# Folding the block-1 conv-branch gate projection (the WGB tiles) into the attention-merge loop: weight stream, PSUM placement, ScalarE gating and step schedule

A Trainium2 kernel in raw Bass, reviewed for correctness before it was run.

## The reference

~~~python
import jax, jax.numpy as jnp
from jax import lax
import numpy as np
D_MODEL = 2048
BATCH = 1
SEQ = 512
DEPTH = 1
GLA_HEADS = 4
GLA_KEY_WIDTH = D_MODEL // 2
GLA_VAL_WIDTH = D_MODEL
GLA_DK = GLA_KEY_WIDTH // GLA_HEADS
GLA_DV = GLA_VAL_WIDTH // GLA_HEADS
GLA_GATE_RANK = 16
GLA_GATE_NORMALIZER = 16.0
GLA_CHUNK = 64
CONV_CHANNELS = D_MODEL
CONV_KERNEL = 31
PEER_HEADS = 8
PEER_N_KEYS = 128
PEER_N_EXPERTS = PEER_N_KEYS * PEER_N_KEYS
PEER_DKEY = 256
PEER_HALF = PEER_DKEY // 2
PEER_TOPK = 16
PEER_TOKEN_BLOCK = 128
EPS = 1e-6
IN_SIZES = (GLA_KEY_WIDTH, GLA_KEY_WIDTH, GLA_VAL_WIDTH, GLA_VAL_WIDTH,
            GLA_GATE_RANK, GLA_GATE_RANK, 2 * CONV_CHANNELS, D_MODEL, D_MODEL)
IN_WIDTH = 2 * GLA_KEY_WIDTH + 2 * GLA_VAL_WIDTH + 2 * GLA_GATE_RANK + 2 * CONV_CHANNELS + 2 * D_MODEL
kernel_name = "hybrid_gla_conformer_peer_encoder"
def _rmsnorm(x, g):
    xf = x.astype(jnp.float32)
    y = xf * lax.rsqrt(jnp.mean(xf * xf, axis=-1, keepdims=True) + EPS)
    return (y * g.astype(jnp.float32)).astype(x.dtype)
def _layernorm(x, g, b):
    xf = x.astype(jnp.float32)
    mu = jnp.mean(xf, axis=-1, keepdims=True)
    xc = xf - mu
    y = xc * lax.rsqrt(jnp.mean(xc * xc, axis=-1, keepdims=True) + EPS)
    return (y * g.astype(jnp.float32) + b.astype(jnp.float32)).astype(x.dtype)
def _to_heads(t, n_heads):
    B, S, W = t.shape
    return t.reshape(B, S, n_heads, W // n_heads).transpose(0, 2, 1, 3)
def _gla_scan(q, k, v, log_a, strict):
    B, H, S, dk = q.shape
    dv = v.shape[-1]
    nc = S // GLA_CHUNK
    def chunks(t):
        return jnp.moveaxis(t.reshape(B, H, nc, GLA_CHUNK, t.shape[-1]), 2, 0)
    mask = jnp.tril(jnp.ones((GLA_CHUNK, GLA_CHUNK), bool), -1 if strict else 0)[:, :, None]
    def step(state, inp):
        qc, kc, vc, gc = inp
        b = jnp.cumsum(gc.astype(jnp.float32), axis=2)
        inter = jnp.einsum('bhid,bhde->bhie', qc * jnp.exp(b), state)
        diff = b[:, :, :, None, :] - b[:, :, None, :, :]
        decay = jnp.where(mask, jnp.exp(jnp.where(mask, diff, 0.0)), 0.0)
        scores = jnp.einsum('bhid,bhjd,bhijd->bhij', qc, kc, decay)
        intra = jnp.einsum('bhij,bhje->bhie', scores, vc)
        b_last = b[:, :, -1:, :]
        new_state = (jnp.exp(b_last[:, :, 0, :])[..., None] * state
                     + jnp.einsum('bhjd,bhje->bhde', kc * jnp.exp(b_last - b), vc))
        return new_state, inter + intra
    state0 = jnp.zeros((B, H, dk, dv), jnp.float32)
    _, o = lax.scan(step, state0, (chunks(q), chunks(k), chunks(v), chunks(log_a)))
    return jnp.moveaxis(o, 0, 2).reshape(B, H, S, dv)
def _peer(h, w_q, keys, u_tab, v_tab):
    T, D = h.shape
    def block(hb):
        tb = hb.shape[0]
        q = (hb @ w_q).reshape(tb, PEER_HEADS, 2, PEER_HALF)
        s = jnp.einsum('thcd,hcnd->thcn', q, keys).astype(jnp.float32)
        s_top, i_top = lax.top_k(s, PEER_TOPK)
        cand_s = s_top[:, :, 0, :, None] + s_top[:, :, 1, None, :]
        cand_i = i_top[:, :, 0, :, None] * PEER_N_KEYS + i_top[:, :, 1, None, :]
        cand_s = cand_s.reshape(tb, PEER_HEADS, PEER_TOPK * PEER_TOPK)
        cand_i = cand_i.reshape(tb, PEER_HEADS, PEER_TOPK * PEER_TOPK)
        best_s, best_pos = lax.top_k(cand_s, PEER_TOPK)
        idx = jnp.take_along_axis(cand_i, best_pos, axis=-1)
        gate = jax.nn.softmax(best_s, axis=-1)
        u = jnp.take(u_tab, idx, axis=0)
        act = jax.nn.gelu(jnp.einsum('thkd,td->thk', u, hb).astype(jnp.float32), approximate=False)
        w = (gate * act).astype(hb.dtype)
        return jnp.einsum('thk,thkd->td', w, jnp.take(v_tab, idx, axis=0))
    out = lax.map(block, h.reshape(T // PEER_TOKEN_BLOCK, PEER_TOKEN_BLOCK, D))
    return out.reshape(T, D)
def setup_inputs(seed: int = 0) -> dict:
    key = jax.random.key(seed)
    ks = jax.random.split(key, 24)
    L, D = DEPTH, D_MODEL
    def nrm(k, shape, scale):
        return jax.random.normal(k, shape, jnp.float32) * scale
    return {
        "x": nrm(ks[0], (BATCH, SEQ, D), 1.0),
        "norm1_g": 1.0 + nrm(ks[1], (L, D), 0.02),
        "w_in": nrm(ks[2], (L, D, IN_WIDTH), D ** -0.5),
        "gla_gk_fwd_w": nrm(ks[3], (L, GLA_GATE_RANK, GLA_KEY_WIDTH), GLA_GATE_RANK ** -0.5),
        "gla_gk_fwd_b": nrm(ks[4], (L, GLA_KEY_WIDTH), 0.1),
        "gla_gk_bwd_w": nrm(ks[5], (L, GLA_GATE_RANK, GLA_KEY_WIDTH), GLA_GATE_RANK ** -0.5),
        "gla_gk_bwd_b": nrm(ks[6], (L, GLA_KEY_WIDTH), 0.1),
        "gla_onorm_g": 1.0 + nrm(ks[7], (L, GLA_HEADS, GLA_DV), 0.02),
        "gla_w_o": nrm(ks[8], (L, GLA_VAL_WIDTH, D), GLA_VAL_WIDTH ** -0.5),
        "conv_w": nrm(ks[9], (L, CONV_KERNEL, CONV_CHANNELS), CONV_KERNEL ** -0.5),
        "conv_b": nrm(ks[10], (L, CONV_CHANNELS), 0.01),
        "conv_ln_g": 1.0 + nrm(ks[11], (L, CONV_CHANNELS), 0.02),
        "conv_ln_b": nrm(ks[12], (L, CONV_CHANNELS), 0.01),
        "conv_w_pw2": nrm(ks[13], (L, CONV_CHANNELS, D), CONV_CHANNELS ** -0.5),
        "w_out": nrm(ks[14], (L, D, D), D ** -0.5),
        "norm2_g": 1.0 + nrm(ks[15], (L, D), 0.02),
        "peer_w_q": nrm(ks[16], (L, D, PEER_HEADS * PEER_DKEY), D ** -0.5),
        "peer_keys": nrm(ks[17], (L, PEER_HEADS, 2, PEER_N_KEYS, PEER_HALF), PEER_HALF ** -0.5),
        "peer_u": nrm(ks[18], (L, PEER_N_EXPERTS, D), D ** -0.5),
        "peer_v": nrm(ks[19], (L, PEER_N_EXPERTS, D), PEER_HEADS ** -0.5),
        "final_norm_g": 1.0 + nrm(ks[20], (D,), 0.02),
    }
def reference(x, norm1_g, w_in, gla_gk_fwd_w, gla_gk_fwd_b, gla_gk_bwd_w, gla_gk_bwd_b,
              gla_onorm_g, gla_w_o, conv_w, conv_b, conv_ln_g, conv_ln_b, conv_w_pw2, w_out,
              norm2_g, peer_w_q, peer_keys, peer_u, peer_v, final_norm_g):
    B, S, D = x.shape
    offsets = np.cumsum(IN_SIZES)[:-1].tolist()
    for l in range(DEPTH):
        h = _rmsnorm(x, norm1_g[l])
        proj = h @ w_in[l]
        q, k, v, og, gkf, gkb, glu, ga, gb = jnp.split(proj, offsets, axis=-1)
        qh = _to_heads(q, GLA_HEADS) * (GLA_DK ** -0.5)
        kh = _to_heads(k, GLA_HEADS)
        vh = _to_heads(v, GLA_HEADS)
        log_af = jax.nn.log_sigmoid((gkf @ gla_gk_fwd_w[l] + gla_gk_fwd_b[l]).astype(jnp.float32)) / GLA_GATE_NORMALIZER
        log_ab = jax.nn.log_sigmoid((gkb @ gla_gk_bwd_w[l] + gla_gk_bwd_b[l]).astype(jnp.float32)) / GLA_GATE_NORMALIZER
        o_f = _gla_scan(qh, kh, vh, _to_heads(log_af, GLA_HEADS), False)
        flip = lambda t: jnp.flip(t, axis=2)
        o_b = flip(_gla_scan(flip(qh), flip(kh), flip(vh), flip(_to_heads(log_ab, GLA_HEADS)), True))
        o = (o_f + o_b).transpose(0, 2, 1, 3)
        o = _rmsnorm(o, gla_onorm_g[l])
        o = (o * jax.nn.silu(og.reshape(B, S, GLA_HEADS, GLA_DV))).reshape(B, S, GLA_VAL_WIDTH).astype(x.dtype)
        y_a = o @ gla_w_o[l]
        a_in, a_gate = jnp.split(glu, 2, axis=-1)
        u = a_in * jax.nn.sigmoid(a_gate)
        u = lax.conv_general_dilated(u, conv_w[l][:, None, :], window_strides=(1,),
                                     padding=[(CONV_KERNEL // 2, CONV_KERNEL // 2)],
                                     dimension_numbers=('NWC', 'WIO', 'NWC'),
                                     feature_group_count=CONV_CHANNELS) + conv_b[l]
        u = jax.nn.silu(_layernorm(u, conv_ln_g[l], conv_ln_b[l]))
        y_b = u @ conv_w_pw2[l]
        merged = jax.nn.sigmoid(ga) * y_a + jax.nn.sigmoid(gb) * y_b
        x = x + merged @ w_out[l]
        h2 = _rmsnorm(x, norm2_g[l]).reshape(B * S, D)
        x = x + _peer(h2, peer_w_q[l], peer_keys[l], peer_u[l], peer_v[l]).reshape(B, S, D)
    return _rmsnorm(x, final_norm_g)
_drawn_inputs = setup_inputs
def setup_inputs(seed=0):
    import zlib
    import numpy as np
    out = dict(_drawn_inputs(seed))
    spreads = {}
    factors = {'gla_gk_fwd_b': 3.084,
     'gla_gk_bwd_b': 3.06,
     'gla_onorm_g': 46.358,
     'conv_b': 4.042,
     'conv_ln_g': 40.974,
     'conv_ln_b': 80.518,
     'final_norm_g': 23.715,
     'norm2_g': 15.858}
    for name, (base, spread) in spreads.items():
        noise = np.random.default_rng([zlib.crc32(name.encode()), seed]).standard_normal(out[name].shape)
        drawn = base * np.exp(spread * noise) if base else spread * noise
        out[name] = __import__('jax').numpy.asarray(drawn.astype(out[name].dtype))
    for name, factor in factors.items():
        out[name] = (out[name] * factor).astype(out[name].dtype)
    return out
~~~

## The kernel before

This version passed the check below.

Parts that the change does not touch are left out, as marked.

~~~python
import concourse.bass as bass
from concourse import mybir
from contextlib import ExitStack
import numpy as np
P = 128
F32 = mybir.dt.float32
U32 = mybir.dt.uint32
I32 = mybir.dt.int32
ALU = mybir.AluOpType
ACT = mybir.ActivationFunctionType
AX = mybir.AxisListType
D = 2048
T = 512
KT = D // P
NB = T // P
HEADS = 4
DK = 256
DV = 512
MT = DK // P
RANK = 16
TAPS = 31
PAD = TAPS // 2
EPS = 1e-6
PH = 8
NK = 128
TOP = 16
REF = P // 2
CLAMP = 16.0 * 80.0
LOW = -3.0e38
WQ, WK, WOG, WGLU, WGATE, WGA, WGB = 0, 8, 16, 32, 48, 64, 80
OV, OOG, OGK = 2048, 4096, 6144
R_N1, R_CB, R_LG, R_LB, R_CW = 0, 1, 2, 3, 4
R_GK = R_CW + TAPS
ROWS = R_GK + 1
T1 = T - P
T2 = T - 2 * P
NB2 = NB - 2
GL = P + PAD
KEEP = P - PAD
TN = T1 - PAD
TILE = 2048
RING = 4
QUART = KT // 4
HEAD_TILES = 8
SB_GLU0 = HEADS * HEAD_TILES
SB_OG0 = SB_GLU0 + 32
SB_MA0 = SB_OG0 + 16
SB_MB0 = SB_MA0 + 32
SB_OUT0 = SB_MB0 + 32
SB_WQ0 = SB_OUT0 + 16
SB_GLU1 = SB_WQ0 + 2 * PH
SB_OG1 = SB_GLU1 + 4
SB_MA1 = SB_OG1 + 32
SB_MA1_LAST = SB_MA1 + 36
SB_GB1 = SB_MA1_LAST + 8
SB_PW1 = SB_GB1 + 16
SB_OUT1 = SB_PW1 + 16
SB_WQ1 = SB_OUT1 + 16
SB_MA2 = SB_WQ1 + 2 * PH
SB_MB2 = SB_MA2 + 32
SB_OUT2 = SB_MB2 + 32
SB_WQ2 = SB_OUT2 + 16
UNITS = NB * PH
SIDE = 3 * PH
STEPS = 2 * PH * TOP
SLOTS = 4
TURN_AT = (4, 14, 25, 36, 46, 55, 64, 73, 81)
OG_AT = (4, 7)
IT_AT = (2, 5)
X1_AT = 80
GB_AT = 79
XC_AT, SQUARE_AT = 84, 85
RSTD_AT, ROOT_AT, RECIP_AT = 89, 89, 90
SCALE1_AT, SILU1_AT = 91, 91
PW_AT = 95
SCALE2_AT, SILU2_AT = 96, 97
RES1_AT = (103, 105, 107, 109)
NORM1_AT = 110
QUERY1_AT = 115
FIND_AT = 5
EARLY = {0: 3, 1: 4, 2: 5, 3: 6}
M2_AT, M2_EVERY = P + 4, 5
X2_AT = P + 46
RES2_AT = (P + 85, P + 89, P + 93, P + 97)
NORM2_AT = P + 98
QUERY2_AT = P + 109
SUMS_FROM = P + 106
COPY_AT = 11
CLOSE_AT, LAST_CLOSE_AT = 0, 1
EXP_AT = 11
GATE_OUT_AT = 12
SCORES_AT = 13
SUMS_AT, ROOTS_AT, SCALE_AT = 9, 12, 14
QUERY_FROM, QUERY_STEP = 4, 4
class Chain:
    def __init__(self, eng, sem):
        self.eng, self.sem, self.n = eng, sem, 0
    def enter(self):
        self.start = self.n
    def leave(self):
        self.wait()
        self.eng.sem_inc(self.sem, self.start - self.n)
# ... lines 103 to 114 left out
def hybrid_block(nc, x, x_t, col_rows, w_in, w_v, w_ga, w_gb, w_gk, gk_f_w, gk_b_w, onorm_g, w_o, w_oq, w_pw2, w_pwq, w_out, norm2_g, w_q,
                 keys, uv_tab, final_g, out):
    def piece(w, at):
        return w[bass.ds(at, 1)].rearrange("a p f -> p (a f)")
    ctx = ExitStack()
    with ctx:
        def sb(name, shape, dt=F32):
            return ctx.enter_context(nc.sbuf_tensor(name, shape, dt))
        def sem(name):
            return ctx.enter_context(nc.semaphore(name))
# ... lines 125 to 136 left out
        YB = KT * T
        YB = KT * T
        RU, MG = YB, YB + 2 * SLOTS * D
        SG = MG + 4096
# ... lines 141 to 149 left out
        ones_d = gate_all[:, PH:2 * PH, :].rearrange("p u k -> p (u k)")
        hT = view(arena_h, 0, KT, T)
        h2T = view(arena_h, 0, KT, T)
        oT = view(arena_o, 0, KT, T)
        x2 = view(arena_o, 0, KT, T)
        cv = view(arena_c, 0, KT, T)
# ... lines 156 to 226 left out
        qh0 = view(arena_c, MG, 2, P)
        def topk_work(at, n, **more):
            w, o = {}, at
            for name, shape, kind in (
# ... lines 231 to 247 left out
        REST = PH - 1
# ... lines 249 to 271 left out
        HAD = 16 * STEPS // SLOTS
# ... lines 273 to 284 left out
        ps = [ctx.enter_context(nc.psum_tensor(f"bank{n}", [P, 512], F32)) for n in range(8)]
# ... lines 286 to 335 left out
        og0 = dict(mm=sem("og0_mm"), sig=sem("og0_sig"), used=sem("og0_used"))
        og1 = dict(mm=sem("og1_mm"), sig=sem("og1_sig"), used=sem("og1_used"))
        ln0, ln1 = ({what: sem(f"ln{n}_{what}")
                     for what in ("sum", "xc", "sq", "ms", "root", "scaled", "act")}
# ... lines 340 to 395 left out
        def reached(m, first, count):
            at = m * NB * NB + first
            return reach[:, at:at + (count - 1) * (NB + 1) + 1:NB + 1, :]
        def reach_flat(m, first, count):
            at = m * NB * NB + first
            return reach[:, at:at + count, :].rearrange("p b t -> p (b t)")
        def o_bank(c):
            return ps[(4, 5, 0, 1)[c]]
        @block.sync
        def _(sp):
            for c in range(4):
                sp.dma_start(hT[:, 4 * c:4 * c + 4, :], x_t[:, 4 * c:4 * c + 4, :]).then_inc(x_in[c], 16)
            def load(n, i, per, src):
                hold(sp, w_used, i * per + (n + 1), sp_passed)
                sp.dma_start(slot_all(n), src).then_inc(w_in_slot[n % RING], 16)
            def loads(n, i, per, w, at, count):
                for m in range(count):
                    load(n + m, i, per, piece(w, at + m))
            with sp.Fori(0, HEADS) as h:
                loads(0, h, HEAD_TILES, w_in, h * 2 + WQ, 2)
                loads(2, h, HEAD_TILES, w_in, h * 2 + WK, 2)
                loads(4, h, HEAD_TILES, w_v, h * 4, 4)
            def pair_loads(first, w_gate, o_gate, w_val, o_val):
                with sp.Fori(0, KT // 2) as i:
                    loads(first, i, 4, w_gate, i * 2 + o_gate, 2)
                    loads(first + 2, i, 4, w_val, i * 2 + o_val, 2)
            def row_loads(first, w, o):
                with sp.Fori(0, KT // 4) as i:
                    loads(first, i, 4, w, i * 4 + o, 4)
            pair_loads(SB_GLU0, w_in, WGATE, w_in, WGLU)
            row_loads(SB_OG0, w_in, WOG)
            def group_loads(first, w_gate, w_val):
                with sp.Fori(0, KT // 4) as i:
                    loads(first, i, 8, w_gate, i * 4, 4)
                    loads(first + 4, i, 8, w_val, i * 4, 4)
            group_loads(SB_MA0, w_ga, w_oq)
            group_loads(SB_MB0, w_gb, w_pwq)
            row_loads(SB_OUT0, w_out, 0)
            row_loads(SB_WQ0, w_q, 0)
            loads(SB_GLU1, 0, 4, w_in, WGATE, 2)
            loads(SB_GLU1 + 2, 0, 4, w_in, WGLU, 2)
            with sp.Fori(0, 4) as j:
                loads(SB_OG1, j, 8, w_in, j * 4 + WOG, 4)
                loads(SB_OG1 + 4, j, 8, w_in, j * 2 + (WGATE + 2), 2)
                loads(SB_OG1 + 6, j, 8, w_in, j * 2 + (WGLU + 2), 2)
            with sp.Fori(0, 3) as j:
                for a in range(2):
                    loads(SB_MA1 + 4 * a, j, 12, w_in, j * 4 + (WGA + 2 * a), 2)
                    loads(SB_MA1 + 4 * a + 2, j, 12, w_o, j * 4 + 2 * a, 2)
                loads(SB_MA1 + 8, j, 12, w_in, j * 2 + (WGATE + 10), 2)
                loads(SB_MA1 + 10, j, 12, w_in, j * 2 + (WGLU + 10), 2)
            for a in range(2):
                loads(SB_MA1_LAST + 4 * a, 0, 8, w_in, WGA + 12 + 2 * a, 2)
                loads(SB_MA1_LAST + 4 * a + 2, 0, 8, w_o, 12 + 2 * a, 2)
            row_loads(SB_GB1, w_in, WGB)
            row_loads(SB_PW1, w_pw2, 0)
            row_loads(SB_OUT1, w_out, 0)
            row_loads(SB_WQ1, w_q, 0)
            pair_loads(SB_MA2, w_in, WGA, w_o, 0)
            pair_loads(SB_MB2, w_in, WGB, w_pw2, 0)
            row_loads(SB_OUT2, w_out, 0)
            row_loads(SB_WQ2, w_q, 0)
            for b in range(NB - 1):
                sp.wait_ge(fin_y, b + 1)
                sp.dma_start(by_tile(out_d[b]), block_of(x2, b)).then_inc(out_done, 16)
            for half in range(2):
                part = slice(half * (D // 2), (half + 1) * (D // 2))
                sp.wait_ge(fin_y, NB + half)
                sp.dma_start(out_d[NB - 1][:, part], y_last[:, part]).then_inc(out_done, 16)
            sp.wait_ge(out_done, 16 * (NB + 1))
        @block.gpsimd
        def _(pool):
            G = nc.gpsimd
            G.memset(ident[:], 0.0).then_inc(const_step, 1)
            pool.wait_ge(const_step, 1)
            G.affine_select(out=ident[:], in_=ident[:], compare_op=ALU.not_equal, fill=1.0, base=0,
                            pattern=[[-1, P]], channel_multiplier=1).then_inc(consts, 1)
            G.memset(ones_d, 1.0 / D).then_inc(consts, 1)
            G.memset(later, 1.0).then_inc(const_step, 1)
# ... lines 475 to 483 left out
            for U in range(2 * PH):
                pool.wait_ge(idx_ready, U + 1)
                for k in range(TOP):
                    n = U * TOP + k
                    at = bass.IndirectOffsetOnAxis(ap=idx_cur[:, U % 2, k:k + 1], axis=0)
                    pool.wait_ge(row_used, n + 1)
                    pool.indirect_dma_start(out=slot_of(n), out_offset=None, in_=uv_tab, in_offset=at)\
                        .then_inc(landed(n)[0], 16)
            def pair_gathers(idx_sem, idx, idx_first, first):
                with pool.Fori(0, PH // 2) as i:
                    for m in range(2):
                        hold(pool, idx_sem, i * 2 + (idx_first + m + 1), pool_passed)
                        for k in range(TOP):
                            n = m * TOP + k
                            at = bass.IndirectOffsetOnAxis(ap=idx[:, m, k:k + 1], axis=0)
                            hold(pool, uv_used, i * 2 * TOP + (first + n + 1), pool_passed)
                            s = n % SLOTS
                            pool.indirect_dma_start(out=uv_row[s], out_offset=None, in_=uv_tab, in_offset=at)\
                                .then_inc(uv_ready[s], 16)
            pair_gathers(idx_ready, idx_cur, 2 * PH, 0)
            pair_gathers(idx2_ready, idx_cur2, 0, PH * TOP)
        @block.scalar
        def _(act):
            A = nc.scalar.activation
            act.dma_start(cols[:], col_rows).then_inc(cols_in, 16)
            act.dma_start(wgk, w_gk).then_inc(wgk_in, 16)
            for c in range(4):
                act.wait_ge(x_in[c], 16)
                A(sq_x[:, 4 * c:4 * c + 2, :], hT[:, 4 * c:4 * c + 2, :], ACT.Square).then_inc(n1_sq, 1)
            act.wait_ge(n1_ms, 1)
            A(rstd_x, rstd_x, ACT.Sqrt).then_inc(n1_root, 1)
# ... lines 515 to 519 left out
            with act.Fori(0, HEADS) as h:
# ... lines 521 to 547 left out
                def ot_out(c):
                    act.wait_ge(ot_tr, h * 4 + (c + 1))
                    A(oT[:, bass.ds(h * 4, 4), c * P:c * P + P],
                      ps[6 + c % 2][:].rearrange("p (m t) -> p m t", t=P), ACT.Copy).then_inc(ot_ev, 1)
                for c in range(NB):
# ... lines 553 to 560 left out
                ot_out(NB - 1)
            def two(bank, w):
                return ps[bank][:, 0:2 * w].rearrange("p (m t) -> p m t", t=w)
            def gates0(name, dst, w, base=0):
                p = pair[name]
                with act.Fori(0, KT // 4) as i:
                    for m in range(2):
                        act.wait_ge(p["gate"], i * 2 + (base + m + 1))
                        act.wait_ge(p["use"], i * 2 + (base + m + 1))
                        A(dst[:, m], two(4 + 2 * m, w), ACT.Sigmoid).then_inc(p["sig"], 1)
            gates0("glu0", sig0, GL)
            act.dma_start(gbc2, norm2_g.broadcast_to([P, D])).then_inc(gbc_in, 16)
            act.dma_start(keysT, keys.rearrange("p (h n) -> p h n", n=NK)).then_inc(keys_in, 16)
            def og0_silu(n):
                act.wait_ge(og0["mm"], n + 1)
                A(ps[n][:, 0:2 * P], ps[n][:, 0:2 * P], ACT.Silu).then_inc(og0["sig"], 1)
            def group_gate0(n):
                p = pair["m0"]
                act.wait_ge(p["gate"], n + 1)
                act.wait_ge(p["use"], n + 1)
                A(sigm0[:, n % 2, :], ps[4 + 2 * (n % 2)][:], ACT.Sigmoid).then_inc(p["sig"], 1)
            for n in range(8):
                og0_silu(n)
# ... lines 584 to 588 left out
            A(root0, rstd0, ACT.Sqrt).then_inc(ln0["root"], 1)
            def ln_out(ln, t, lo, hi):
                A(cv[:, t, lo:hi], cv[:, t, lo:hi], ACT.Silu, bias=cols[:, t, R_LB:R_LB + 1],
                  scale=cols[:, t, R_LG:R_LG + 1]).then_inc(ln["act"], 1)
            for t in range(KT):
# ... lines 594 to 647 left out
            def glu1_gates(j):
                p = pair["glu1"]
                for m in range(2):
                    act.wait_ge(p["gate"], 2 * j + m + 1)
                    act.wait_ge(p["use"], 2 * j + m + 1)
                    A(sig1[:, m, 0:TN], ps[m][:, 0:TN], ACT.Sigmoid).then_inc(p["sig"], 1)
            def first_taps(j):
                act.wait_ge(pair["glu1"]["use"], 2 * j + 4)
                for m in range(2):
                    t = 2 * j + m
                    A(cv[:, t, P:T], upad1[:, m, 0:T1], ACT.Identity, bias=cols[:, t, R_CB:R_CB + 1],
                      scale=cols[:, t, R_CW:R_CW + 1]).then_inc(tap1, 1)
            def og1_silu(j, s):
                for m in range(2):
                    act.wait_ge(og1["mm"], 4 * j + 2 * s + m + 1)
                    bank = ps[4 + 2 * s + m][:, 0:T1]
                    A(bank, bank, ACT.Silu).then_inc(og1["sig"], 1)
            def ma1_gates(q):
                p = pair["ma1"]
                act.wait_ge(p["gate"], q + 1)
                act.wait_ge(p["use"], q + 2)
                A(sigm1, two(6 - 2 * (q % 2), P), ACT.Sigmoid).then_inc(p["sig"], 1)
            def mb1_gates(n):
                p = pair["mb1"]
                act.wait_ge(p["gate"], n + 1)
                A(sgb1[:, 2 * n:2 * n + 2, :], two(4 + n % 4, P), ACT.Sigmoid).then_inc(p["sig"], 1)
            def gates2(n):
                p = pair["m2"]
                act.wait_ge(p["gate"], n + 1)
                act.wait_ge(p["use"], n + 2)
                A(sigm2, two(4 + 2 * (n % 2), T2), ACT.Sigmoid).then_inc(p["sig"], 1)
            def beside(s):
                for j in range(8):
                    r = s - TURN_AT[j]
                    if r == -1:
                        glu1_gates(j)
                    if r == 0:
                        first_taps(j)
                    if j < 4 and r + 1 in OG_AT:
                        og1_silu(j, OG_AT.index(r + 1))
                    if j >= 4 and r + 1 in IT_AT:
                        ma1_gates(2 * (j - 4) + IT_AT.index(r + 1))
                if s == X1_AT:
                    act.wait_ge(pair["ma1"]["use"], 2 + 8)
                    act.dma_start(block_of(x2, 1), by_tile(x_d[1])).then_inc(x_in[1], 16)
                if 0 <= s - GB_AT < 4:
                    mb1_gates(s - GB_AT)
                if 0 <= s - SQUARE_AT < 4:
                    for t in range(4 * (s - SQUARE_AT), 4 * (s - SQUARE_AT) + 4):
                        act.wait_ge(ln1["xc"], t // 2 + 1)
                        if t >= 2:
                            act.wait_ge(ln1["sq_used"], t - 1)
                        A(sqr1[:, t % 2, :], cv[:, t, P:T], ACT.Square).then_inc(ln1["sq"], 1)
                if 0 <= s - (SQUARE_AT + 1) < 4:
                    mb1_gates(4 + s - (SQUARE_AT + 1))
                if s == ROOT_AT:
                    act.wait_ge(ln1["ms"], 1)
                    A(rstd1, rstd1, ACT.Sqrt).then_inc(ln1["root"], 1)
                if 0 <= s - SILU1_AT < 2:
                    for t in range(8 * (s - SILU1_AT), 8 * (s - SILU1_AT) + 8):
                        act.wait_ge(ln1["scaled"], t // 4 + 1)
                        ln_out(ln1, t, P, 2 * P)
                if 0 <= s - SILU2_AT < 8:
                    for t in range(2 * (s - SILU2_AT), 2 * (s - SILU2_AT) + 2):
                        act.wait_ge(ln1["scaled"], 4 + t // 2 + 1)
                        ln_out(ln1, t, 2 * P, T)
                if s == PW_AT + 9:
                    act.wait_ge(pair["mb1"]["use"], 2 + 8)
                    act.dma_start(gbc2, norm2_g.broadcast_to([P, D])).then_inc(gbc_in, 16)
                if s == NORM1_AT:
                    act.wait_ge(out1["free"], 2 + 4)
                    norm2_sum(1, junk_h)
                if s == NORM1_AT + 1:
                    norm2_root(1)
                if s == NORM1_AT + 3:
                    norm2_out(1)
                if 0 <= s - QUERY1_AT < 2 * PH and (s - QUERY1_AT) % 2 == 0:
                    h = (s - QUERY1_AT) // 2
                    queries_out(PH + h, h % 2, 1, qh1)
# ... lines 727 to 770 left out
            with act.Fori(2 * PH, 3 * PH - 2) as U:
# ... lines 772 to 779 left out
                unit_on_diag(U, head_beside)
            unit_on_diag(3 * PH - 2, lambda k: exponentials(3 * PH - 1, 1, work_2) if k == EXP_AT else None)
            unit_on_diag(3 * PH - 1, lambda k: None)
            def final_sums(blocks):
                for b in blocks:
# ... lines 785 to 822 left out
        def _(dve):
            V = nc.vector
# ... lines 825 to 844 left out
            dve.wait_ge(n1_mm, 1)
            V.tensor_scalar(rstd_x, ps[0][:], EPS, None, ALU.add).then_inc(n1_ms, 1)
            dve.wait_ge(n1_root, 1)
            chain.step(V.reciprocal(rstd_x, rstd_x))
# ... lines 849 to 854 left out
            with dve.Fori(0, HEADS) as h:
# ... lines 856 to 913 left out
                chain.leave()
            def by_two(bank, w):
                return ps[bank][:, 0:2 * w].rearrange("p (m t) -> p m t", t=w)
            chain.step(V.memset(upad0, 0.0))
            p = pair["glu0"]
            with dve.Fori(0, KT // 4) as i:
                chain.enter()
                for m in range(2):
                    dve.wait_ge(p["val"], i * 2 + (m + 1))
                    dve.wait_ge(p["sig"], i * 2 + (m + 1))
                    V.tensor_tensor(upad0[:, :, PAD:PAD + GL], by_two(5 + 2 * m, GL), sig0[:, m], ALU.mult)\
                        .then_inc(p["use"], 1)
# ... lines 926 to 946 left out
            def og0_scale(n):
                dve.wait_ge(og0["sig"], n + 1)
                dst = oT[:, 2 * n:2 * n + 2, 0:P]
                V.tensor_tensor(dst, by_two(n, P), dst, ALU.mult).then_inc(og0["used"], 1)
# ... lines 951 to 955 left out
            def merge0(n):
                p = pair["m0"]
                dve.wait_ge(p["val"], n + 1)
                dve.wait_ge(p["sig"], n + 1)
                V.tensor_tensor(tmp0 if n >= 4 else mg0[:, n, :], ps[5 + 2 * (n % 2)][:], sigm0[:, n % 2, :], ALU.mult)\
                    .then_inc(p["use"], 1)
# ... lines 962 to 976 left out
            dve.wait_ge(ln0["sum"], 2)
            V.tensor_scalar(rstd0, ps[1][:, 0:P], EPS, None, ALU.add).then_inc(ln0["ms"], 1)
            dve.wait_ge(ln0["root"], 1)
            V.reciprocal(rstd0, root0).then_inc(ln0["ms"], 1)
# ... lines 981 to 1097 left out
            def glu1_take(j):
# ... lines 1099 to 1103 left out
                for m in range(2):
                    dve.wait_ge(p["val"], 2 * j + m + 1)
                    dve.wait_ge(p["sig"], 2 * j + m + 1)
                    V.tensor_tensor(upad1[:, m, 2 * PAD:PAD + T1], ps[2 + m][:, 0:TN], sig1[:, m, 0:TN], ALU.mult)\
                        .then_inc(p["use"], 1)
# ... lines 1109 to 1124 left out
            def og1_scale(j, s):
                for m in range(2):
                    t = 4 * j + 2 * s + m
                    dve.wait_ge(og1["sig"], t + 1)
                    V.tensor_tensor(oT[:, t, P:T], ps[4 + 2 * s + m][:, 0:T1], oT[:, t, P:T], ALU.mult)\
                        .then_inc(og1["used"], 1)
            def ma1_merge(q):
                p = pair["ma1"]
                dve.wait_ge(p["val"], q + 1)
                dve.wait_ge(p["sig"], q + 1)
                V.tensor_tensor(mgT1[:, 2 * q:2 * q + 2, :], by_two(7 - 2 * (q % 2), P), sigm1, ALU.mult)\
                    .then_inc(p["use"], 1)
            def mb1_merge(n):
                p = pair["mb1"]
                dst = mgT1[:, 2 * n:2 * n + 2, :]
                dve.wait_ge(p["val"], n + 1)
                if n == 0:
                    dve.wait_ge(p["sig"], 8)
                else:
                    dve.wait_ge(mg1_done, n)
# ... lines 1145 to 1148 left out
            def merge2(n):
                p = pair["m2"]
                dst = mgT2[:, 2 * (n % 8):2 * (n % 8) + 2, :]
                dve.wait_ge(p["val"], n + 1)
                dve.wait_ge(p["sig"], n + 1)
                val = by_two(5 + 2 * (n % 2), T2)
                if n < 8:
                    V.tensor_tensor(dst, val, sigm2, ALU.mult).then_inc(p["use"], 1)
                else:
                    chain.step(V.tensor_tensor(sigm2, val, sigm2, ALU.mult))
                    V.tensor_tensor(dst, sigm2, dst, ALU.add).then_inc(p["use"], 1)
            def beside(s):
# ... lines 1161 to 1175 left out
                if s == RSTD_AT:
                    dve.wait_ge(ln1["sq_used"], KT)
                    V.tensor_scalar(rstd1, ps[1][:, 0:T1], EPS, None, ALU.add).then_inc(ln1["ms"], 1)
                if s == RECIP_AT:
                    dve.wait_ge(ln1["root"], 1)
# ... lines 1181 to 1241 left out
            for U in range(2 * PH):
# ... lines 1243 to 1246 left out
                for k in range(TOP):
# ... lines 1248 to 1260 left out
                    if s < SUMS_FROM and not takes:
                        add_row(s)
            def add_sums(b, bank, free):
                for q in range(4):
                    dst = x2[:, 4 * q:4 * q + 4, b * P:b * P + P]
# ... lines 1266 to 1352 left out
        def _(pe):
            M = nc.tensor.matmul
            def transposes(banks_first, n_banks, src, done, ready):
                for g in range(n_banks):
# ... lines 1357 to 1360 left out
                    last.then_inc(done, 1)
            def tile_ready(n, i=None, per=0):
                if i is None:
                    pe.wait_ge(w_in_slot[n % RING], 16 * (n // RING + 1))
                else:
                    pe.wait_ge(w_in_slot[n % RING], i * (16 // RING * per) + 16 * (n // RING + 1))
            pe.sem_inc(w_used, RING - 1)
            pe.wait_ge(consts, 2)
# ... lines 1369 to 1374 left out
            for k in range(KT):
                pe.wait_ge(n1_done, k + 1)
                last = M(ps[6][0:32 + RANK, :], wgk[:, k, :], hT[:, k, :], start=k == 0, stop=k == KT - 1)
            last.then_inc(glow_mm, 1)
            def project(slot, act_in, bank, lo=0, hi=T, at=0):
                for k in range(KT):
                    last = M(ps[bank][:, at:at + hi - lo], w_tile(slot)[:, k, :], act_in[:, k, lo:hi],
                             start=k == 0, stop=k == KT - 1)
                    if k == 0:
                        last.then_inc(w_used, 1)
                return last
            def scores(h, j):
                def part(bank, lo, hi, d, moving):
                    for m in range(MT):
                        last = M(ps[bank][:, lo:hi], km[:, d, m, j * P:j * P + P], moving(m),
                                 start=m == 0, stop=m == MT - 1)
                    return last
# ... lines 1392 to 1404 left out
            for h in range(HEADS):
                for n in range(2 * MT):
                    tile_ready(n, h, HEAD_TILES)
                    project(n, hT, n).then_inc(q_mm, 1)
                    if h and n == 0:
                        heads_out(h - 1, NB - 1)
# ... lines 1411 to 1419 left out
                for s in range(4):
                    tile_ready(4 + s, h, HEAD_TILES)
                    for k in range(QUART):
                        kk = s * QUART + k
                        for b in range(NB):
                            last = M(ps[b][:], hT[:, kk, b * P:b * P + P], w_quart(s)[:, k, :],
                                     start=kk == 0, stop=kk == KT - 1)
                            if k == 0 and b == 0:
                                last.then_inc(w_used, 1)
                            if kk == KT - 1:
                                last.then_inc(v_mm, 1)
                pe.wait_ge(z_qk, h * 4 + 4)
                pe.wait_ge(z_reach, h * 4 + 4)
                for j in range(NB):
                    scores(h, j)
                for c in range(NB):
                    for j in range(NB):
                        if c == 0:
                            pe.wait_ge(sc_done, h * 4 + (j + 1))
                        last = M(o_bank(c)[:], pair_w[:, j, c * P:c * P + P], v_tok[:, j, :],
                                 start=j == 0, stop=j == NB - 1)
                    last.then_inc(o_mm, 1)
                    if c:
                        heads_out(h, c - 1)
            heads_out(HEADS - 1, NB - 1)
            pe.wait_ge(ot_ev, HEADS * 4)
            def two_tiles(first, i, per, act_in, bank, lo, hi):
                for m in range(2):
                    tile_ready(first + m, i, per)
                    last = project(first + m, act_in, bank, lo, hi, m * (hi - lo))
                return last
            def pairs(name, first, val_in, lo, hi, base=0):
                p = pair[name]
                with pe.Fori(0, KT // 4) as i:
                    for m in range(2):
                        pe.wait_ge(p["use"], i * 2 + (base + m + 1))
                        two_tiles(first + 4 * m, i, 8, hT, 4 + 2 * m, lo, hi).then_inc(p["gate"], 1)
                        two_tiles(first + 4 * m + 2, i, 8, val_in, 5 + 2 * m, lo, hi).then_inc(p["val"], 1)
            pairs("glu0", SB_GLU0, hT, 0, GL)
            for n in range(8):
                if n == 4:
                    pe.wait_ge(pair["glu0"]["use"], 2 + 8)
                two_tiles(SB_OG0 + 2 * n, None, 0, hT, n, 0, P).then_inc(og0["mm"], 1)
            pe.wait_ge(og0["used"], 1)
            pe.wait_ge(ln0["added"], 1)
            M(ps[0][:, 0:P], ones_d, sq0[:, 0, :], start=True, stop=True).then_inc(ln0["sum"], 1)
            def columns(first, i, per, tokens, bank):
                for s in range(4):
                    tile_ready(first + s, i, per)
                    for k in range(QUART):
                        kk = s * QUART + k
                        last = M(ps[bank][:], tokens[:, kk, 0:P], w_quart(s)[:, k, :],
                                 start=kk == 0, stop=kk == KT - 1)
                        if k == 0:
                            last.then_inc(w_used, 1)
                return last
            def groups0(first, val_in, base):
                p = pair["m0"]
                for n in range(4):
                    m = n % 2
                    pe.wait_ge(p["use"], base + n + 1)
                    columns(first + 8 * n, None, 0, hT, 4 + 2 * m).then_inc(p["gate"], 1)
                    columns(first + 8 * n + 4, None, 0, val_in, 5 + 2 * m).then_inc(p["val"], 1)
                    if base + n == 0:
                        pe.wait_ge(ln0["added"], 2)
                        M(ps[1][:, 0:P], ones_d, sq0[:, 0, :], start=True, stop=True).then_inc(ln0["sum"], 1)
            pe.wait_ge(og0["used"], 8)
            groups0(SB_MA0, oT, 0)
            pe.wait_ge(ln0["act"], KT)
            groups0(SB_MB0, cv, 4)
# ... lines 1490 to 1494 left out
            for g in range(4):
                merged_turn(g)
            def project_out(i, first, lhs, nb, bank0, out, ready=None):
                for g in range(2):
                    for s in range(4):
# ... lines 1500 to 1521 left out
            def head_scores(hg, m, nb, qh):
                for c in range(2):
# ... lines 1524 to 1528 left out
                    last.then_inc(s_mm, 1)
            def query(hg, first, i, per, m, act_in, lo, nb, qh):
                for c in range(2):
                    tile_ready(first + c, i, per)
                    project(first + c, act_in, 4 * m + c, lo, lo + nb * P).then_inc(pq_mm, 1)
                head_scores(hg, m, nb, qh)
            norm2_turn(0)
            pe.wait_ge(n2_ev, 4)
            pe.wait_ge(keys_in, 16)
            with pe.Fori(0, PH // 2) as i:
                for m in range(2):
                    query(i * 2 + m, SB_WQ0 + 2 * m, i, 4, m, h2T, 0, 1, qh0)
            pe.wait_ge(s_ev, 2 * PH)
            def glu1(first, i, per, before, j):
                p = pair["glu1"]
                for m in range(2):
                    pe.wait_ge(p["use"], j * 2 + (2 * before + m + 1))
                    tile_ready(first + m, i, per)
                    project(first + m, hT, m, P + PAD, T).then_inc(p["gate"], 1)
                for m in range(2):
                    tile_ready(first + 2 + m, i, per)
                    project(first + 2 + m, hT, 2 + m, P + PAD, T).then_inc(p["val"], 1)
            def ma1(first, i, per, a, count):
                p = pair["ma1"]
                pe.wait_ge(p["use"], count)
                two_tiles(first, i, per, hT, 6 - 2 * a, P, 2 * P).then_inc(p["gate"], 1)
                two_tiles(first + 2, i, per, oT, 7 - 2 * a, P, 2 * P).then_inc(p["val"], 1)
            glu1(SB_GLU1, 0, 4, 0, 0)
            with pe.Fori(0, 4) as j:
                for n in range(4):
                    pe.wait_ge(og1["used"], j * 4 + (n + 1))
                    tile_ready(SB_OG1 + n, j, 8)
                    project(SB_OG1 + n, hT, 4 + n, P, T).then_inc(og1["mm"], 1)
                glu1(SB_OG1 + 4, j, 8, 1, j)
            pe.wait_ge(og1["used"], 4 + KT)
            with pe.Fori(0, 3) as j:
                for a in range(2):
                    ma1(SB_MA1 + 4 * a, j, 12, a, j * 2 + (a + 1))
                glu1(SB_MA1 + 8, j, 12, 5, j)
            for a in range(2):
                ma1(SB_MA1_LAST + 4 * a, 0, 8, a, 6 + a + 1)
            def mb1_gate(n):
                if n >= 4:
                    pe.wait_ge(pair["mb1"]["sig"], n - 3)
                two_tiles(SB_GB1 + 2 * n, None, 0, hT, 4 + n % 4, P, 2 * P).then_inc(pair["mb1"]["gate"], 1)
            pe.wait_ge(pair["ma1"]["use"], 2 + 8)
            for n in range(4):
                mb1_gate(n)
            pe.wait_ge(pair["glu1"]["use"], 2 + KT)
            pe.wait_ge(cv1_done, KT)
            for t in range(KT):
                last = M(ps[0][:, 0:T1], ones_d, cv[:, t, P:T], start=t == 0, stop=t == KT - 1)
            last.then_inc(ln1["sum"], 1)
            for n in range(4):
                for t in range(4 * n, 4 * n + 4):
                    pe.wait_ge(ln1["sq"], t + 1)
                    M(ps[1][:, 0:T1], ones_d, sqr1[:, t % 2, :], start=t == 0, stop=t == KT - 1)\
                        .then_inc(ln1["sq_used"], 1)
                mb1_gate(4 + n)
            pe.wait_ge(ln1["act"], KT)
            with pe.Fori(0, KT // 4) as i:
                for m in range(2):
                    pe.wait_ge(pair["mb1"]["use"], i * 2 + (m + 1))
                    two_tiles(SB_PW1 + 2 * m, i, 4, cv, 2 + m, P, 2 * P).then_inc(pair["mb1"]["val"], 1)
            pe.wait_ge(mg1_done, 8)
            pe.wait_ge(pair["mb1"]["sig"], 8)
            with pe.Fori(0, 2) as i:
                project_out(i, SB_OUT1, lambda kk, b: mgT1[:, kk, :], 1, 4, out1)
            norm2_turn(1)
            pe.wait_ge(n2_ev, 8)
            with pe.Fori(0, PH // 2) as i:
                for m in range(2):
                    query(i * 2 + (PH + m), SB_WQ1 + 2 * m, i, 4, m, h2T, P, 1, qh1)
            pe.wait_ge(s_ev, 4 * PH)
            pairs("m2", SB_MA2, oT, 2 * P, T)
            pe.wait_ge(pair["m2"]["use"], 2 + 8)
            pe.wait_ge(ln1["act"], 2 * KT)
            pairs("m2", SB_MB2, cv, 2 * P, T, 8)
            pe.wait_ge(pair["m2"]["use"], 2 + 16)
            with pe.Fori(0, 2) as i:
                project_out(i, SB_OUT2, lambda kk, b: mgT2[:, kk, b * P:b * P + P], NB2, 0, out2)
            for b in range(2, NB):
                norm2_turn(b)
            pe.wait_ge(n2_ev, 16)
            for c in range(2):
                tile_ready(SB_WQ2 + c, 0, 4)
                project(SB_WQ2 + c, h2T2, c, 0, T2).then_inc(pq_mm, 1)
            pe.wait_ge(row_used, SUMS_FROM + SLOTS)
            for s in range(SUMS_FROM, STEPS):
# ... lines 1618 to 1681 left out
_INS = ["x", "x_t", "col_rows", "w_in", "w_v", "w_ga", "w_gb", "w_gk", "gla_gk_fwd_w", "gla_gk_bwd_w", "gla_onorm_g",
# ... lines 1683 to 1689 left out
def laid_out(inputs):
    w_in = inputs["w_in"][0]
    out = dict(inputs)
    out["w_in"] = in_tiles(np.concatenate([w_in[:, :OV], w_in[:, OOG:OGK], w_in[:, OGK + 2 * RANK:]], axis=1))
# ... lines 1694 to 1712 left out
def kernel(**inputs):
# ... lines 1714 to 1720 left out
    for name in _INS:
        a = np.ascontiguousarray(inputs[name])
        arrays["in_" + name] = a
        args.append(nc.dram_tensor("in_" + name, a.shape, mb.dt.from_np(a.dtype), kind="ExternalInput").ap())
    out = nc.dram_tensor("out_0", (1, T, D), mb.dt.float32, kind="ExternalOutput").ap()
# ... lines 1726 to 1729 left out
~~~

## The change

The block-1 gates for the conv branch were a separate run of sixteen weight tiles after the attention merge. This version streams those tiles two at a time beside the matching `WGA` and `w_o` tiles, so the loads and matmuls spread over the earlier turns. Each gate pair goes into the unused upper half of the PSUM bank that already holds the attention gates, and ScalarE takes its sigmoid into `sgb1` just before `ma1_gates`. The step constants are re-spaced to even out the turns and bring the layernorm and output projection closer together.

~~~diff
--- before.py
+++ after.py
@@ -50,11 +50,10 @@
 SB_WQ0 = SB_OUT0 + 16
 SB_GLU1 = SB_WQ0 + 2 * PH
 SB_OG1 = SB_GLU1 + 4
 SB_MA1 = SB_OG1 + 32
-SB_MA1_LAST = SB_MA1 + 36
-SB_GB1 = SB_MA1_LAST + 8
-SB_PW1 = SB_GB1 + 16
+SB_MA1_LAST = SB_MA1 + 48
+SB_PW1 = SB_MA1_LAST + 12
 SB_OUT1 = SB_PW1 + 16
 SB_WQ1 = SB_OUT1 + 16
 SB_MA2 = SB_WQ1 + 2 * PH
 SB_MB2 = SB_MA2 + 32
@@ -63,20 +62,19 @@
 UNITS = NB * PH
 SIDE = 3 * PH
 STEPS = 2 * PH * TOP
 SLOTS = 4
-TURN_AT = (4, 14, 25, 36, 46, 55, 64, 73, 81)
+TURN_AT = (4, 14, 24, 35, 45, 55, 65, 76, 86)
 OG_AT = (4, 7)
-IT_AT = (2, 5)
-X1_AT = 80
-GB_AT = 79
-XC_AT, SQUARE_AT = 84, 85
-RSTD_AT, ROOT_AT, RECIP_AT = 89, 89, 90
-SCALE1_AT, SILU1_AT = 91, 91
-PW_AT = 95
-SCALE2_AT, SILU2_AT = 96, 97
-RES1_AT = (103, 105, 107, 109)
-NORM1_AT = 110
+IT_AT = (3, 6)
+X1_AT = 84
+XC_AT, SQUARE_AT = 87, 88
+RSTD_AT, ROOT_AT, RECIP_AT = 92, 92, 93
+SCALE1_AT, SILU1_AT = 94, 94
+PW_AT = 96
+SCALE2_AT, SILU2_AT = 97, 98
+RES1_AT = (104, 106, 108, 110)
+NORM1_AT = 111
 QUERY1_AT = 115
 FIND_AT = 5
 EARLY = {0: 3, 1: 4, 2: 5, 3: 6}
 M2_AT, M2_EVERY = P + 4, 5
@@ -439,16 +437,17 @@
                 loads(SB_OG1 + 4, j, 8, w_in, j * 2 + (WGATE + 2), 2)
                 loads(SB_OG1 + 6, j, 8, w_in, j * 2 + (WGLU + 2), 2)
             with sp.Fori(0, 3) as j:
                 for a in range(2):
-                    loads(SB_MA1 + 4 * a, j, 12, w_in, j * 4 + (WGA + 2 * a), 2)
-                    loads(SB_MA1 + 4 * a + 2, j, 12, w_o, j * 4 + 2 * a, 2)
-                loads(SB_MA1 + 8, j, 12, w_in, j * 2 + (WGATE + 10), 2)
-                loads(SB_MA1 + 10, j, 12, w_in, j * 2 + (WGLU + 10), 2)
+                    loads(SB_MA1 + 6 * a, j, 16, w_in, j * 4 + (WGB + 2 * a), 2)
+                    loads(SB_MA1 + 6 * a + 2, j, 16, w_in, j * 4 + (WGA + 2 * a), 2)
+                    loads(SB_MA1 + 6 * a + 4, j, 16, w_o, j * 4 + 2 * a, 2)
+                loads(SB_MA1 + 12, j, 16, w_in, j * 2 + (WGATE + 10), 2)
+                loads(SB_MA1 + 14, j, 16, w_in, j * 2 + (WGLU + 10), 2)
             for a in range(2):
-                loads(SB_MA1_LAST + 4 * a, 0, 8, w_in, WGA + 12 + 2 * a, 2)
-                loads(SB_MA1_LAST + 4 * a + 2, 0, 8, w_o, 12 + 2 * a, 2)
-            row_loads(SB_GB1, w_in, WGB)
+                loads(SB_MA1_LAST + 6 * a, 0, 12, w_in, WGB + 12 + 2 * a, 2)
+                loads(SB_MA1_LAST + 6 * a + 2, 0, 12, w_in, WGA + 12 + 2 * a, 2)
+                loads(SB_MA1_LAST + 6 * a + 4, 0, 12, w_o, 12 + 2 * a, 2)
             row_loads(SB_PW1, w_pw2, 0)
             row_loads(SB_OUT1, w_out, 0)
             row_loads(SB_WQ1, w_q, 0)
             pair_loads(SB_MA2, w_in, WGA, w_o, 0)
@@ -669,9 +668,10 @@
                 A(sigm1, two(6 - 2 * (q % 2), P), ACT.Sigmoid).then_inc(p["sig"], 1)
             def mb1_gates(n):
                 p = pair["mb1"]
                 act.wait_ge(p["gate"], n + 1)
-                A(sgb1[:, 2 * n:2 * n + 2, :], two(4 + n % 4, P), ACT.Sigmoid).then_inc(p["sig"], 1)
+                gates = ps[6 - 2 * (n % 2)][:, 2 * P:4 * P].rearrange("p (m t) -> p m t", t=P)
+                A(sgb1[:, 2 * n:2 * n + 2, :], gates, ACT.Sigmoid).then_inc(p["sig"], 1)
             def gates2(n):
                 p = pair["m2"]
                 act.wait_ge(p["gate"], n + 1)
                 act.wait_ge(p["use"], n + 2)
@@ -685,22 +685,19 @@
                         first_taps(j)
                     if j < 4 and r + 1 in OG_AT:
                         og1_silu(j, OG_AT.index(r + 1))
                     if j >= 4 and r + 1 in IT_AT:
+                        mb1_gates(2 * (j - 4) + IT_AT.index(r + 1))
                         ma1_gates(2 * (j - 4) + IT_AT.index(r + 1))
                 if s == X1_AT:
                     act.wait_ge(pair["ma1"]["use"], 2 + 8)
                     act.dma_start(block_of(x2, 1), by_tile(x_d[1])).then_inc(x_in[1], 16)
-                if 0 <= s - GB_AT < 4:
-                    mb1_gates(s - GB_AT)
                 if 0 <= s - SQUARE_AT < 4:
                     for t in range(4 * (s - SQUARE_AT), 4 * (s - SQUARE_AT) + 4):
                         act.wait_ge(ln1["xc"], t // 2 + 1)
                         if t >= 2:
                             act.wait_ge(ln1["sq_used"], t - 1)
                         A(sqr1[:, t % 2, :], cv[:, t, P:T], ACT.Square).then_inc(ln1["sq"], 1)
-                if 0 <= s - (SQUARE_AT + 1) < 4:
-                    mb1_gates(4 + s - (SQUARE_AT + 1))
                 if s == ROOT_AT:
                     act.wait_ge(ln1["ms"], 1)
                     A(rstd1, rstd1, ACT.Sqrt).then_inc(ln1["root"], 1)
                 if 0 <= s - SILU1_AT < 2:
@@ -1442,12 +1439,12 @@
                     if c:
                         heads_out(h, c - 1)
             heads_out(HEADS - 1, NB - 1)
             pe.wait_ge(ot_ev, HEADS * 4)
-            def two_tiles(first, i, per, act_in, bank, lo, hi):
+            def two_tiles(first, i, per, act_in, bank, lo, hi, at=0):
                 for m in range(2):
                     tile_ready(first + m, i, per)
-                    last = project(first + m, act_in, bank, lo, hi, m * (hi - lo))
+                    last = project(first + m, act_in, bank, lo, hi, at + m * (hi - lo))
                 return last
             def pairs(name, first, val_in, lo, hi, base=0):
                 p = pair[name]
                 with pe.Fori(0, KT // 4) as i:
@@ -1550,10 +1547,11 @@
                     project(first + 2 + m, hT, 2 + m, P + PAD, T).then_inc(p["val"], 1)
             def ma1(first, i, per, a, count):
                 p = pair["ma1"]
                 pe.wait_ge(p["use"], count)
-                two_tiles(first, i, per, hT, 6 - 2 * a, P, 2 * P).then_inc(p["gate"], 1)
-                two_tiles(first + 2, i, per, oT, 7 - 2 * a, P, 2 * P).then_inc(p["val"], 1)
+                two_tiles(first, i, per, hT, 6 - 2 * a, P, 2 * P, 2 * P).then_inc(pair["mb1"]["gate"], 1)
+                two_tiles(first + 2, i, per, hT, 6 - 2 * a, P, 2 * P).then_inc(p["gate"], 1)
+                two_tiles(first + 4, i, per, oT, 7 - 2 * a, P, 2 * P).then_inc(p["val"], 1)
             glu1(SB_GLU1, 0, 4, 0, 0)
             with pe.Fori(0, 4) as j:
                 for n in range(4):
                     pe.wait_ge(og1["used"], j * 4 + (n + 1))
@@ -1562,19 +1560,13 @@
                 glu1(SB_OG1 + 4, j, 8, 1, j)
             pe.wait_ge(og1["used"], 4 + KT)
             with pe.Fori(0, 3) as j:
                 for a in range(2):
-                    ma1(SB_MA1 + 4 * a, j, 12, a, j * 2 + (a + 1))
-                glu1(SB_MA1 + 8, j, 12, 5, j)
+                    ma1(SB_MA1 + 6 * a, j, 16, a, j * 2 + (a + 1))
+                glu1(SB_MA1 + 12, j, 16, 5, j)
             for a in range(2):
-                ma1(SB_MA1_LAST + 4 * a, 0, 8, a, 6 + a + 1)
-            def mb1_gate(n):
-                if n >= 4:
-                    pe.wait_ge(pair["mb1"]["sig"], n - 3)
-                two_tiles(SB_GB1 + 2 * n, None, 0, hT, 4 + n % 4, P, 2 * P).then_inc(pair["mb1"]["gate"], 1)
+                ma1(SB_MA1_LAST + 6 * a, 0, 12, a, 6 + a + 1)
             pe.wait_ge(pair["ma1"]["use"], 2 + 8)
-            for n in range(4):
-                mb1_gate(n)
             pe.wait_ge(pair["glu1"]["use"], 2 + KT)
             pe.wait_ge(cv1_done, KT)
             for t in range(KT):
                 last = M(ps[0][:, 0:T1], ones_d, cv[:, t, P:T], start=t == 0, stop=t == KT - 1)
@@ -1583,9 +1575,8 @@
                 for t in range(4 * n, 4 * n + 4):
                     pe.wait_ge(ln1["sq"], t + 1)
                     M(ps[1][:, 0:T1], ones_d, sqr1[:, t % 2, :], start=t == 0, stop=t == KT - 1)\
                         .then_inc(ln1["sq_used"], 1)
-                mb1_gate(4 + n)
             pe.wait_ge(ln1["act"], KT)
             with pe.Fori(0, KT // 4) as i:
                 for m in range(2):
                     pe.wait_ge(pair["mb1"]["use"], i * 2 + (m + 1))
~~~

## The check

The check is the build for the chip, then a run in the instruction-level simulator with its race detector on. The run must end, and the outputs must be finite and agree with the reference within bounds. The ways it can end:

A. it passes
B. a data race: two accesses to the same memory (SBUF, PSUM or DRAM) that nothing orders, a PSUM bank conflict among them
C. a semaphore race: a wait that different increments can meet, or an increment or clear that is not ordered with a wait and can change what the wait sees
D. deadlock or hang: instructions wait on each other for ever, whether the build finds the cycle, the simulator stops, or the run times out
E. NaN or inf turns up in an output or on the way
F. wrong values: finite, but they differ from the reference by more than the check allows
G. a read of memory that was never written or still holds another tile's data, or an access out of bounds
H. the build refuses the kernel: no space, an operand or instruction that the hardware rules do not allow, or a check of the builder such as low-precision accumulation
I. the chip stops the program with an error

## The review, before the run

**Weight stream.** `SB_MA1` is 212, a multiple of `RING`. Three trips of 16 tiles give `SB_MA1_LAST` = 260, and 12 more give `SB_PW1` = 272, the same end as the old 36 + 8 + 16. With `per` 16, `tile_ready` adds 64 per trip, which is four loads of 16 per slot. SP and PE use the same order in each trip: GB, GA and `w_o` at offsets 0/2/4 and 6/8/10, then the glu tiles at 12 and 14. The WGB indices run over j*4 + 2a for j = 0..2, then 12 + 2a, so all sixteen are covered once. Safe.

**Counts.** `pair["mb1"]["gate"]` gets 3*2 + 2 = 8 increments. `mb1_gates(n)` waits for n + 1 with n = 0..7. The `mb1` `sig` total is still 8, as `mb1_merge(0)` and PE's wait before `project_out` require. Safe.

**PSUM shape and accumulation.** `at + m * (hi - lo)` gives columns 256–383 and 384–511, inside one 512-column bank. Each group finishes before the next `start` in that bank, so clearing the written-bits of a finished group costs nothing. Safe.

**Reuse two items later.** Bank 6 or 4 is rewritten at q + 2 after `pe.wait_ge(p["use"], count)`, so merge q has finished. Merge q waits for `ma1_gates(q)`, which ScalarE issues after `mb1_gates(q)`. In-order ScalarE completion closes this.

**The same bank within one item.** This place deserves the least trust. `ma1` first runs `two_tiles(first, i, per, hT, 6 - 2 * a, P, 2 * P, 2 * P).then_inc(pair["mb1"]["gate"], 1)`. With no wait on ScalarE it then runs `two_tiles(first + 2, i, per, hT, 6 - 2 * a, P, 2 * P)`. Both write bank `6 - 2 * a`, the first in columns 256–511 and the second in columns 0–255.

ScalarE's `mb1_gates(n)` waits only for `act.wait_ge(p["gate"], n + 1)`, where `p` is `pair["mb1"]`. That count arrives when the upper half is done. From then on ScalarE may read columns 256–511 while PE makes its 32 matmul writes to columns 0–255. No semaphore orders that read with those writes in either direction. The wait on `ma1` `gate` comes one instruction later, in `ma1_gates`.

For q = 0: PE raises `mb1` gate to 1 and starts `WGA` tile 0 in bank 6. If ScalarE is already waiting at step 47, it starts its Sigmoid on bank 6 at once. The pattern occurs eight times, alternating banks 6 and 4.

Bytes are disjoint, but the bank and all four quadrants are shared. The Trainium skill's PSUM page says two engines in one bank and quadrant collide even at different columns, and that guarding must be per bank. The visible older code keeps to that: gates and values sit in different banks, and `two_tiles` signals only after both halves. The old separate gate pass also gave each pair its own bank.

**SBUF target.** `sgb1` is now written from step 47 instead of 79. Its view is not shown. `gbc2` is reloaded only after `mb1` `use` reaches 10, which suggests `sgb1` overlays `gbc2`, last needed by the block-0 norm. An overlap with `sig1` or `sigm1` would now matter, and it cannot be excluded from the text shown.

**Schedule.** `ma1_gates` stays one step ahead of the `IT_AT` step, and item 7 falls at step 81, before `X1_AT` 84. Squares run at 88–91 and `ROOT_AT` is 92, the old spacing. `NORM1_AT` moves to 111 while `QUERY1_AT` stays 115. ScalarE's `norm2_out(1)` at 114 still precedes the first `queries_out`, so a cycle looks unlikely.

**Numerics.** The same products are formed with the same accumulation order and dtype.

Chances: A 27%, B 60%, C 2%, D 4%, E 1%, F 4%, G 1%, H 1%, I 0%.

Forecast: B

## The result

The version failed with a data race.

~~~text
PsumBankConflict: PSUM bank conflict (core 0): Activation READ(bank6) and the earlier PE WRITE(bank6) both use PSUM bank 6, partitions 0-31, and nothing orders them: the earlier instruction is PE instruction #2798 and engine Activation is only synchronized with PE instructions through #2770. Two engines may not access one 2048-byte PSUM bank within the same 32-partition quadrant at the same time, reads included and whether or not their bytes overlap (here partitions 0-127 on PE and 0-127 on Activation): the bank is one single-ported RAM per partition and the hardware does not arbitrate. On trn2 the NEFF runs to completion and NRT reports TRAINIUM_NC_ERROR_TYPE_PSUM_COLLISION (NRT_EXEC_COMPLETED_WITH_ERR, code 1004), a colliding read can return corrupted data and a colliding Activation or DVE write is mostly dropped; measured for every pairing of a PE write, an Activation read or write and a DVE read or write in one block, clean across quadrants and across banks. Order the two with a semaphore wait, or put them on different banks. (neuron-cc's scheduler fences such pairs, in a pass concourse does not run; Tile serializes the accesses to each PSUM bank.)
Prior Instruction I-14136 :  PE Matmult out=[dt.float32@bank6_set+128:[[512, 128], [1, 128]]] in=[dt.float32@arena_h_set+5760:[[8192, 128], [1, 128]], dt.float32@wring_set+7552:[[8192, 128], [1, 128]]] start_tensor_calc=False stop_tensor_calc=False tile_size=(128, 128) tile_position=(0, 0) 
Current Instruction I-3456 : ACT Activation wait:S[mb1_gate]>=1 out=[dt.float32@arena_c_set+24576:[[30604, 128], [1, 256]]] in=[dt.float32@bank6_set+256:[[512, 128], [1, 256]], 0, 1, 0] func=ActivationFunctionType.Sigmoid  update:S[mb1_sig]++1
~~~

## The repair

A later version passed the same check. Against the failing version:

~~~diff
--- before.py
+++ after.py
@@ -662,19 +662,19 @@
                     bank = ps[4 + 2 * s + m][:, 0:T1]
                     A(bank, bank, ACT.Silu).then_inc(og1["sig"], 1)
             def ma1_gates(q):
                 p = pair["ma1"]
                 act.wait_ge(p["gate"], q + 1)
                 act.wait_ge(p["use"], q + 2)
                 A(sigm1, two(6 - 2 * (q % 2), P), ACT.Sigmoid).then_inc(p["sig"], 1)
             def mb1_gates(n):
                 p = pair["mb1"]
-                act.wait_ge(p["gate"], n + 1)
+                act.wait_ge(pair["ma1"]["gate"], n + 1)
                 gates = ps[6 - 2 * (n % 2)][:, 2 * P:4 * P].rearrange("p (m t) -> p m t", t=P)
                 A(sgb1[:, 2 * n:2 * n + 2, :], gates, ACT.Sigmoid).then_inc(p["sig"], 1)
             def gates2(n):
                 p = pair["m2"]
                 act.wait_ge(p["gate"], n + 1)
                 act.wait_ge(p["use"], n + 2)
                 A(sigm2, two(4 + 2 * (n % 2), T2), ACT.Sigmoid).then_inc(p["sig"], 1)
             def beside(s):
                 for j in range(8):
@@ -1542,19 +1542,19 @@
                     pe.wait_ge(p["use"], j * 2 + (2 * before + m + 1))
                     tile_ready(first + m, i, per)
                     project(first + m, hT, m, P + PAD, T).then_inc(p["gate"], 1)
                 for m in range(2):
                     tile_ready(first + 2 + m, i, per)
                     project(first + 2 + m, hT, 2 + m, P + PAD, T).then_inc(p["val"], 1)
             def ma1(first, i, per, a, count):
                 p = pair["ma1"]
                 pe.wait_ge(p["use"], count)
-                two_tiles(first, i, per, hT, 6 - 2 * a, P, 2 * P, 2 * P).then_inc(pair["mb1"]["gate"], 1)
+                two_tiles(first, i, per, hT, 6 - 2 * a, P, 2 * P, 2 * P)
                 two_tiles(first + 2, i, per, hT, 6 - 2 * a, P, 2 * P).then_inc(p["gate"], 1)
                 two_tiles(first + 4, i, per, oT, 7 - 2 * a, P, 2 * P).then_inc(p["val"], 1)
             glu1(SB_GLU1, 0, 4, 0, 0)
             with pe.Fori(0, 4) as j:
                 for n in range(4):
                     pe.wait_ge(og1["used"], j * 4 + (n + 1))
                     tile_ready(SB_OG1 + n, j, 8)
                     project(SB_OG1 + n, hT, 4 + n, P, T).then_inc(og1["mm"], 1)
                 glu1(SB_OG1 + 4, j, 8, 1, j)
~~~

## Which parts matter

Each of these was run through the same check:

- only the part of the repair at lines 671 to 671 (from `act.wait_ge(p["gate"], n + 1)`) of the failing version: passed the check
- only the part of the repair at lines 1551 to 1551 (from `two_tiles(first, i, per, hT, 6 - 2 * a, P, 2 * P, 2 * P).then_inc(pair`) of the failing version: deadlocked ("DeadlockException: Deadlock detected! / simulate(): machine quiescent with 13 timeline(s) still parked — deadlock: /   core 0 I-1448: parked on SemWait { wait: SyncWait { sync_type: semaphore, id: 224, ant_name: Some("row_used"), wait_mode: sem_ge_imm, wait_value: Some(53), wait_reg: None }, receive_overhead_ns: 8 }")

## Why

**The fault.** In `ma1`, PE now projects two pairs of weight tiles into one bank with nothing between them but weight waits:

`two_tiles(first, i, per, hT, 6 - 2 * a, P, 2 * P, 2 * P).then_inc(pair["mb1"]["gate"], 1)`
`two_tiles(first + 2, i, per, hT, 6 - 2 * a, P, 2 * P).then_inc(p["gate"], 1)`

The first fills columns 256–511 and signals. The second fills columns 0–255 of the same bank. On ScalarE, `mb1_gates` waits only for `act.wait_ge(p["gate"], n + 1)` with `p = pair["mb1"]`, so it may read the upper half while PE still writes the lower. The columns are disjoint, but the bank and all partitions are shared.

**The tool's message, counted out.** The reader waits for `mb1_gate` >= 1, so it is `mb1_gates(0)`. It reads 256 columns from `bank6_set+256`.

The PE write goes to `bank6_set+128`, the second tile of the lower pair. Its moving operand is at `arena_h_set+5760`. With 512 tokens per row and a start at token 128, that is 11 * 512 + 128, so k = 11. Its weights at 7552 are 3 * 2048 + 11 * 128: ring slot 3, which is tile `SB_MA1 + 3` = 215.

The distance agrees. From #2770 to #2798 is 28 instructions: 16 matmuls of the first lower tile and 12 of the second, up to k = 11. So #2770 is the last upper-half matmul, the one that carries the `mb1` increment, and ScalarE's knowledge of PE ends there.

**The repair.** Two lines change, and the runs of parts separate them.

- Line 671 alone passed. ScalarE then waits for `pair["ma1"]["gate"]` >= n + 1, raised by the last lower-half matmul of item n. All 64 writes to that bank in the item precede the read.
- Line 1551 alone deadlocked. It takes away the increment while ScalarE still waits for it. In code order ScalarE reaches `mb1_gates(0)` before `ma1_gates(0)`. No printed line raises `mb1` gate any more, so this is a wait without a source, and later work piles up behind it. The reported wait, `row_used` >= 53, matches the Pool gather with n = 52 among the printed lines. That is a later victim; the lines that raise `row_used` are not printed.

So line 671 is the cure. Line 1551 only tidies away an increment that nothing printed waits for once 671 is in place.

**Cure or silence.** It is a real ordering. Up to n = 5 the next write to the bank is item n + 2, which waits for `ma1` `use` >= n + 3; after items 6 and 7 PE waits for `ma1` `use` >= 2 + 8 before it goes on. The final wait `2 + 8` for eight merges implies that `use` starts at 2, so merge n must be done. That merge waits for `ma1_gates(n)`, which ScalarE issues after `mb1_gates(n)`. Both sides of the read are then ordered, and the bank may stay shared.

**Not settled.** The message names one pair, in bank 6. That the other seven items conflict in the same way, alternating banks 6 and 4, is read from the code. How long read and writes would overlap in time is not shown. A separate bank for the upper-half gates would also fit the tool's advice, but was not run.

## On a chip

Yes, if the two accesses overlap in time: the Trainium skill's PSUM page reports measurements of a TensorE write against a ScalarE read in one bank and quadrant, with disjoint columns included. The run ends with status 1004 and the colliding read mostly returns wrong data, which here would put wrong gates into `sgb1`. Whether they overlap in a given run depends on timing that nothing shown measures.

## The review in hindsight

The review was right, and named the pair of accesses the tool then reported: `mb1_gates(0)` reading bank 6 against the `WGA` writes to columns 0–255. The deciding step was to ask what PE does directly after raising `mb1` gate, and to find that "No semaphore orders that read with those writes in either direction". Judging by bank and quadrant instead of by column turned disjoint halves into a conflict.

It also placed the missing order correctly: "The wait on `ma1` `gate` comes one instruction later, in `ma1_gates`". That is the wait which line 671 of the repair puts ahead of the read.

The worry about `sgb1` came to nothing under this check. With its earlier writes kept and only line 671 changed, the version passed. The 60% for B was cautious for a conflict already traced to an instruction pair without a wait.

## What to carry to other kernels

When a change packs a second result into the free columns of a PSUM bank already in use, check every access to that bank against the other engines' accesses to it, reads included, whatever the columns. A completion signal raised between two groups of matmuls in one bank and quadrant lets a waiter that reads that bank and quadrant in too early, unless the second group waits for the reader or the reader also waits for the second group; here the cure was to wait on the last write of the second group. Check as well that the next write to the bank waits for the reader. When moving a wait to another semaphore, change the waiter before or together with removing the old increment, because removing the increment alone deadlocked here.
